# A change to a kernel

A Trainium2 kernel in Tile for eight cores. Each change is traced through the code before it is run; then its result is given, and at the end why.

## The inputs

From the reference program:

~~~python
D_MODEL = 1024
BATCH = 1
SEQ = 256
DEPTH = 1
HGRN_HEADS = 8
HGRN_DK = D_MODEL // HGRN_HEADS
HGRN_DV = D_MODEL // HGRN_HEADS
HGRN_CHUNK = 64
MOBA_HEADS = 8
MOBA_HD = D_MODEL // MOBA_HEADS
MOBA_BLOCK = 256
MOBA_TOPK = 3
MOBA_QCHUNK = 16
ROPE_THETA = 10000.0
D_FF = ((8 * D_MODEL + 3 * 256 - 1) // (3 * 256)) * 256
N_PROJ = 2 * HGRN_HEADS * HGRN_DK + 2 * HGRN_HEADS * HGRN_DV + 3 * MOBA_HEADS * MOBA_HD + 2 * D_MODEL
DN_ALPHA = (2.0 * DEPTH) ** 0.25
DN_BETA = (8.0 * DEPTH) ** -0.25
LN_EPS = 1e-5
RMS_EPS = 1e-6
kernel_name = 'hybrid_hgrn2_moba_deepnorm'
_drawn_inputs = setup_float32
def setup_float32(seed: int = 0) -> dict:
    key = jax.random.key(0)
    ks = jax.random.split(key, 16)
    def nrm(k, shape, scale):
        return jax.random.normal(k, shape, jnp.float32) * scale
    d_a = HGRN_HEADS * HGRN_DV
    d_b = MOBA_HEADS * MOBA_HD
    return {
        'x': nrm(ks[0], (BATCH, SEQ, D_MODEL), 1.0),
        'w_in': nrm(ks[1], (DEPTH, D_MODEL, N_PROJ), D_MODEL ** -0.5),
        'lb_logits': nrm(ks[2], (DEPTH + 1, HGRN_HEADS * HGRN_DK), 0.1),
        'hgrn_norm_w': 1.0 + nrm(ks[3], (DEPTH, d_a), 0.02),
        'w_branch_a': nrm(ks[4], (DEPTH, d_a, D_MODEL), d_a ** -0.5),
        'w_branch_b': nrm(ks[5], (DEPTH, d_b, D_MODEL), d_b ** -0.5),
        'b_gate': nrm(ks[6], (DEPTH, 2 * D_MODEL), 0.1),
        'w_out': nrm(ks[7], (DEPTH, D_MODEL, D_MODEL), D_MODEL ** -0.5 * DN_BETA),
        'ln1_w': 1.0 + nrm(ks[8], (DEPTH, D_MODEL), 0.02),
        'ln1_b': nrm(ks[9], (DEPTH, D_MODEL), 0.02),
        'w_ffn_in': nrm(ks[10], (DEPTH, D_MODEL, 2 * D_FF), D_MODEL ** -0.5),
        'w_ffn_down': nrm(ks[11], (DEPTH, D_FF, D_MODEL), D_FF ** -0.5 * DN_BETA),
        'ln2_w': 1.0 + nrm(ks[12], (DEPTH, D_MODEL), 0.02),
        'ln2_b': nrm(ks[13], (DEPTH, D_MODEL), 0.02),
    }
def setup_float32(seed=0):
    import zlib
    import numpy as np
    out = dict(_drawn_inputs(seed))
    spreads = {}
    factors = {'lb_logits': 8.0,
     'hgrn_norm_w': 24.97,
     'b_gate': 7.994,
     'ln1_w': 2.88,
     'ln1_b': 2.726,
     'ln2_w': 24.012,
     'ln2_b': 22.881,
     'w_branch_b': 3.19}
    for name, (base, spread) in spreads.items():
        noise = np.random.default_rng([zlib.crc32(name.encode()), seed]).standard_normal(out[name].shape)
        drawn = base * np.exp(spread * noise) if base else spread * noise
        out[name] = jnp.asarray(drawn.astype(out[name].dtype))
    for name, factor in factors.items():
        out[name] = (out[name] * factor).astype(out[name].dtype)
    return out
def setup_inputs():
    return {k: jnp.asarray(v).astype(jnp.bfloat16) for k, v in setup_float32(0).items()}
~~~

## The kernel

This version passes the check below.

~~~python
import numpy as np
import ml_dtypes
import concourse.bass as bass
import concourse.tile as tile
from concourse import mybir
from concourse.replica_groups import get_hbm_peer
BF = mybir.dt.bfloat16
F32 = mybir.dt.float32
A = mybir.AluOpType
AF = mybir.ActivationFunctionType
AX8 = ("core_a", "core_b", "hbm")
GROUP = [list(range(8))]
D = 1024
S = 256
NK = 8
FF = 2816
FC = FF // 8
ALPHA = 2.0 ** 0.25
LN_EPS = 1e-5
RMS_EPS = 1e-6
SCALE = 128 ** -0.5
LB_MIN = 5e-5
def input_shard_spec():
    return {
        "lb_logits": (None, AX8),
        "hgrn_norm_w": (None, AX8),
        "w_branch_a": (None, None, AX8),
        "w_branch_b": (None, None, AX8),
        "w_out": (None, None, AX8),
        "w_ffn_down": (None, AX8, None),
    }
def _rope_tables():
    half = 64
    inv = 10000.0 ** (-np.arange(half, dtype=np.float64) / half)
    ang = np.arange(S, dtype=np.float64)[None, :] * inv[:, None]
    c, s = np.cos(ang), np.sin(ang)
    t = np.concatenate([np.concatenate([c, c], 0), np.concatenate([-s, s], 0)], 1) * 128 ** -0.25
    return t.astype(ml_dtypes.bfloat16)
def _block_ones():
    i = np.arange(128) % 16
    return (i[:, None] == i[None, :]).astype(np.float32) / 1024
def kernel(tc: tile.TileContext, ins: dict, outs: list) -> None:
    nc = tc.nc
    V, SC, P, T, SY = nc.vector, nc.scalar, nc.gpsimd, nc.tensor, nc.sync
    out = outs[0]
    rope_d = nc.inline_tensor(_rope_tables(), name="rope_tab")
    bo_d = nc.inline_tensor(_block_ones(), name="blk_ones")
    with tc.sbuf_pool(name="sb", bufs=1) as sb, tc.psum_pool(name="ps", bufs=7) as pp, \
            tc.psum_pool(name="wp", bufs=1) as wpool:
        def tl(shape, dt, name):
            return sb.tile(shape, dt, name=name)
        def ps(name, dt=F32):
            n = 512 if dt == F32 else 1024
            return pp.tile([128, n], dt, name=name, tag="ps")
        xn = tl([128, 2, D], BF, "xn")
        xsrc = ins["x"][0].rearrange("(a p) d -> p a d", p=128)
        vrow = tl([19, 128], BF, "vrow")
        lrow = tl([2, 128], BF, "lrow")
        wz = tl([128, 512], BF, "wz")
        V.memset(wz[:], 0.0)
        rope = tl([128, 2, S], BF, "rope")
        SY.dma_start(out=rope[:], in_=rope_d[:, :].rearrange("p (c t) -> p c t", c=2))
        SY.dma_start(out=lrow[:], in_=ins["lb_logits"][:, :])
        for a in range(2):
            SC.dma_start(out=xn[:, a, :], in_=xsrc[:, a, :])
        pid = SY.partition_id()
        pid_p = P.partition_id()
        wr = ins["w_in"][0].rearrange("(k p) n -> p k n", p=128)
        G_HQ, G_HF, G_HI, G_HG, G_MQ, G_MK, G_MV, G_GA, G_GB = range(9)
        wt = {}
        pair, odd = (pid >> 1).with_bounds(max_val=3), pid & 1
        def load_group(g):
            t = tl([128, NK, 128], BF, f"w{g}")
            SY.dma_start(out=t[:], in_=wr[:, :, bass.ds(pid * 128 + g * 1024, 128)])
            wt[g] = t
        def load_pair(g0, g1):
            t = tl([128, NK, 256], BF, f"w{g0}")
            SY.dma_start(out=t[:], in_=wr[:, :, bass.ds(pair * 256 + odd * ((g1 - g0) * 1024) + g0 * 1024, 256)])
            wt[g0] = t
        def load_rows(r, v):
            SY.dma_start(out=vrow[r:r + v.shape[0], :], in_=v)
        def rows(nm):
            return ins[nm][0].rearrange("(r c) -> r c", c=128)
        load_group(G_HF)
        load_rows(0, rows("ln1_w"))
        load_pair(G_MQ, G_MK)
        load_rows(8, rows("ln1_b"))
        load_group(G_HQ)
        load_pair(G_HI, G_MV)
        load_rows(17, ins["b_gate"][0, bass.ds(pair * 256 + odd * 1024, 256)].rearrange("(a n) -> a n", a=2))
        load_rows(16, ins["hgrn_norm_w"][:, :])
        load_group(G_HG)
        wgate = tl([128, NK, 256], BF, "wgate")
        def load_gate(k0, k1):
            src = wr[:, k0:k1, bass.ds(pair * 256 + odd * 1024 + G_GA * 1024, 256)]
            SY.dma_start(out=wgate[:, k0:k1, :], in_=src)
        load_gate(0, 4)
        wb = {}
        def load_w(nm, gate):
            t = tl([128, NK, 128], BF, nm + "_t")
            if gate:
                gate(t[0:1, 0, 0:1])
            SY.dma_start(out=t[:], in_=ins[nm][0].rearrange("(p k) n -> p k n", k=NK))
            wb[nm] = t
        def v_gate(ap):
            V.memset(ap, 0.0)
        def s_gate(ap):
            SC.activation(ap, wz[0:1, 0:1], AF.Copy)
        wfi = tl([128, NK, 2, FC], BF, "wfi")
        wfd = tl([128, 3, D], BF, "wfd")
        bo = tl([128, 128], F32, "bo")
        lnv = tl([128, 4, 128], BF, "lnv")
        wfsrc = ins["w_ffn_in"][0].rearrange("(k p) n -> p k n", p=128)
        def load_wfi(k, n, eng=V):
            if eng is V:
                V.memset(wfi[0:1, k:k + n, 0, 0:1], 0.0)
            else:
                SC.activation(wfi[0:1, k:k + n, 0, 0:1], wz[0:1, 0:n].unsqueeze(2), AF.Copy)
            for i in range(k, k + n):
                SY.dma_start(out=wfi[:, i], in_=wfsrc[:, i, :].rearrange("p (j f) -> p j f", j=2)
                             [:, :, bass.ds(pid * FC, FC)])
        def load_wfi_half(k, j, gate=None):
            if gate:
                gate(wfi[0:1, k, j, 0:1])
            SY.dma_start(out=wfi[:, k, j, :], in_=wfsrc[:, k, j * FF:(j + 1) * FF][:, bass.ds(pid * FC, FC)])
        for j in range(2):
            load_wfi_half(2, j)
        def load_wfd():
            V.memset(wfd[0:1, 0, 0:1], 0.0)
            SY.dma_start(out=wfd[:, 0:2, :], in_=ins["w_ffn_down"][0, 0:256].rearrange("(k p) n -> p k n", p=128))
            V.memset(wfd[0:1, 2, 0:1], 0.0)
            SY.dma_start(out=wfd[0:96, 2, :], in_=ins["w_ffn_down"][0, 256:352])
        def load_tail():
            V.memset(bo[0:1, 0:1], 0.0)
            SY.dma_start(out=bo[:], in_=bo_d[:, :])
            for i, nm in enumerate(("ln1_w", "ln1_b", "ln2_w", "ln2_b")):
                v = ins[nm][0].rearrange("(j c) -> j c", c=128)
                V.memset(lnv[0:1, i, 0:1], 0.0)
                SY.dma_start(out=lnv[:, i, :], in_=v.unsqueeze(1).broadcast_to([8, 16, 128]))
        ident = tl([128, 128], BF, "ident")
        P.memset(ident[:], 1.0)
        P.affine_select(out=ident[:], in_=ident[:], compare_op=A.is_equal, fill=0.0, base=0,
                        pattern=[[-1, 128]], channel_multiplier=1)
        mneg = tl([128, 128], BF, "mneg")
        P.memset(mneg[:], 0.0)
        P.affine_select(out=mneg[:], in_=mneg[:], compare_op=A.is_ge, fill=-30000.0, base=0,
                        pattern=[[-1, 128]], channel_multiplier=1)
        m01 = tl([128, 128], BF, "m01")
        P.memset(m01[:], 1.0)
        P.affine_select(out=m01[:], in_=m01[:], compare_op=A.is_ge, fill=0.0, base=0,
                        pattern=[[1, 128]], channel_multiplier=-1)
        zrow = wz[0:1, 0:128]
        sel = tl([128, 240], BF, "sel")
        V.memset(sel[:], 0.0)
        V.tensor_copy(sel[:, 112:128], ident[:, 0:16])
        for r in range(1, NK):
            V.tensor_tensor(sel[:, 112:128], sel[:, 112:128], ident[:, 16 * r:16 * (r + 1)], A.add)
        kz, qz = [tl([128, 2, 8, 16], BF, n) for n in ("kz", "qz")]
        V.memset(kz[:, :, 4:8, :], 0.0)
        V.memset(qz[:, :, 0:4, :], 0.0)
        cst = tl([128, 8], F32, "cst")
        P.memset(cst[:, 0:1], 0.0)
        P.memset(cst[:, 1:2], LN_EPS)
        P.memset(cst[:, 2:3], -0.5)
        P.memset(cst[:, 3:4], RMS_EPS)
        P.memset(cst[:, 4:5], float(np.log(0.5)))
        xo = tl([128, 2, 128], BF, "xo")
        P.tensor_copy(xo[:], xn[:, :, bass.ds(pid_p * 128, 128)])
        a_hi = float(ml_dtypes.bfloat16(2 * ALPHA))
        al = [tl([128, 128], BF, f"al{i}") for i in range(2)]
        for t, v in zip(al, (a_hi, 2 * ALPHA - a_hi)):
            P.tensor_scalar(t[:], ident[:], v, None, A.mult)
        eps2 = tl([128, 2], F32, "eps2")
        P.memset(eps2[:], 0.0)
        P.memset(eps2[:, 1:2], LN_EPS * 128)
        H = range(2)
        yaA = [tl([128, NK, 128], BF, f"yaA{h}") for h in H]
        ybA = [tl([128, NK, 128], BF, f"ybA{h}") for h in H]
        gA = [tl([128, NK, 128], BF, f"gA{h}") for h in H]
        rA = [tl([128, NK, 128], BF, f"rA{h}") for h in H]
        stA = [tl([128, 6 * NK + 3], F32, f"stA{h}") for h in H]
        for t in stA:
            P.memset(t[:, 6 * NK:6 * NK + 2], 0.0)
            P.memset(t[:, 6 * NK + 2:6 * NK + 3], 4.0 * D * LN_EPS)
        rO = [tl([128, 128], BF, f"rO{h}") for h in H]
        pA = [tl([128, D], BF, f"pA{h}") for h in H]
        oA = [tl([128, D], BF, f"oA{h}") for h in H]
        QK, HV = [tl([128, 2, S], BF, n) for n in ("QK", "HV")]
        GG = [tl([128, 2, 128], BF, f"GG{h}") for h in H]
        shared = [t[:] for l in ((QK, HV), GG, yaA, ybA, gA, rA, rO, pA, oA) for t in l] + [t[:, 0:6 * NK] for t in stA]
        with tc.collective(replica_groups=GROUP, shared_outs=shared, sems=23) as cc:
            sems = list(cc.sems)
            def bcast(i, dst, src, wait=True, **kw):
                inc = cc.remote_dma_broadcast_einops(dst, src, remote_sem=sems[i], local_sem=sems[20], **kw)
                cc.wait_inc(sems[20], nc.gpsimd.remote_dma_broadcast_local_sem_inc, acquire_for_writing=[src])
                if wait:
                    cc.wait_inc(sems[i], inc, acquire=[dst])
            ET = mybir.EngineType
            def swap(i, dst, src):
                for arm in tc.SwitchCoreId([ET.Pool], n=128):
                    e = arm.logical % 2
                    peer = get_hbm_peer(arm.pa)
                    to = ((0x00ff, 1 - e, peer.peer_routing_id, peer.peer_pid),
                          (0xff00, e, arm.pa.rid, arm.pa.pnc))
                    cc.remote_dma_fused(
                        [bass.RemoteDMATransfer(
                            dma_engine_mask=m, srcs=[bass.Src(src[:, a, :])],
                            dsts=[bass.Dst(dst[:, e, :], rid=rid, pnc=pnc, write_sem=sems[i].sem)])
                            for m, a, rid, pnc in to], local_sem=sems[20])
                    cc.wait_inc(sems[20], 16, acquire_for_writing=[src[:]])
                cc.wait_inc(sems[i], 16, acquire=[dst[:]])
            man = tc.manual_schedule(engines={ET.PE, ET.Activation, ET.DVE, ET.Pool})
            man.__enter__()
            SC.preload_act_table_set("natural_log_exp_and_others")
            wps = wpool.tile([128, 512], F32, name="wps", tag="wp")
            def warm(n):
                for _ in range(n):
                    T.matmul(wps[:, 0:512], wz[:, 0:128], wz[:], start=True, stop=True)
            warm(6)
            xT = tl([128, NK, S], BF, "xT")
            for a in range(2):
                for q in range(2):
                    pt = ps(f"xt{a}{q}", BF)
                    for i in range(4):
                        k = 4 * q + i
                        T.transpose(pt[:, 128 * i:128 * (i + 1)], xn[:, a, 128 * k:128 * (k + 1)], ident[:])
                    dst = xT[:, 4 * q:4 * q + 4, 128 * a:128 * (a + 1)]
                    src = pt[:, 0:512].rearrange("p (k t) -> p k t", k=4)
                    if q == 0:
                        V.tensor_copy(dst, src)
                    else:
                        SC.activation(dst, src, AF.Copy)
            def projT(g, name, a=0):
                p = ps(name)
                for k in range(NK):
                    T.matmul(p[:, 0:S], wt[g][:, k, 128 * a:128 * (a + 1)], xT[:, k, :],
                             start=(k == 0), stop=(k == NK - 1))
                return p
            def projN(g, name, n=128):
                p = ps(name)
                for h in H:
                    for k in range(NK):
                        T.matmul(p[:, n * h:n * (h + 1)], xT[:, k, 128 * h:128 * (h + 1)], wt[g][:, k, :],
                                 start=(k == 0), stop=(k == NK - 1))
                return p
            pl = ps("pl", BF)
            T.transpose(pl[:, 0:2], lrow[:], ident[0:2, 0:2])
            lcol = tl([128, 2], F32, "lcol")
            V.tensor_copy(lcol[:], pl[:, 0:2])
            lt = tl([128, 8], F32, "lt")
            LD, LE, LP, LB, LBF, L1M = [slice(i, i + 1) for i in range(6)]
            V.tensor_tensor(lt[:, LD], lcol[:, 1:2], lcol[:, 0:1], A.subtract)
            V.tensor_scalar(lt[:, LD], lt[:, LD], 40.0, -40.0, A.min, A.max)
            SC.activation(lt[:, LE], lt[:, LD], AF.Exp)
            SC.activation(lt[:, LP], lt[:, LE], AF.Ln, bias=1.0)
            SC.activation(lt[:, LB], lt[:, LP], AF.Exp, scale=-1.0)
            p_hf = projT(G_HF, "p_hf")
            zc = tl([128, S], F32, "zc")
            V.tensor_scalar(zc[:], p_hf[:, 0:S], -40.0, None, A.max)
            V.tensor_scalar(lt[:, LBF], lt[:, LB], LB_MIN, None, A.max)
            V.tensor_tensor(lt[:, L1M], lt[:, LD], lt[:, LP], A.subtract)
            Ez = tl([128, S], F32, "Ez")
            SC.activation(Ez[:], zc[:], AF.Exp, scale=-1.0)
            l2 = tl([128, S], F32, "l2")
            SC.activation(l2[:], Ez[:], AF.Ln, scale=lt[:, LBF], bias=1.0)
            l1 = tl([128, S], F32, "l1")
            SC.activation(l1[:], Ez[:], AF.Ln, bias=1.0)
            SC.preload_act_table_set("exp_and_others")
            warm(3)
            p_qk0 = projT(G_MQ, "p_qk0", 0)
            p_qk = [p_qk0, [ps(f"p_qk1{u}") for u in H]]
            for u in H:
                for k in range(NK):
                    T.matmul(p_qk[1][u][:, 0:128], wt[G_MQ][:, k, 128:256], xT[:, k, 128 * u:128 * (u + 1)],
                             start=(k == 0), stop=(k == NK - 1))
            p_hq = projT(G_HQ, "p_hq")
            qkr = tl([128, 2, S], BF, "qkr")
            sw = tl([128, 2, S], BF, "sw")
            t0, t1 = [tl([128, 2, S], BF, f"qk_{i}") for i in range(2)]
            def qk_src(a, u):
                return (p_qk[0][:, 0:S], slice(0, S)) if a == 0 else \
                    (p_qk[1][u][:, 0:128], slice(128 * u, 128 * (u + 1)))
            def rope_swap(a, u=0):
                p, ts = qk_src(a, u)
                SC.activation(sw[64:128, a, ts], p[0:64], AF.Copy)
                SC.activation(sw[0:64, a, ts], p[64:128], AF.Copy)
            def rope_t0(a, u=0):
                p, ts = qk_src(a, u)
                V.tensor_tensor(t0[:, a, ts], p, rope[:, 0, ts], A.mult)
            def rope_t1(a):
                V.tensor_tensor(t1[:, a, :], sw[:, a, :], rope[:, 1, :], A.mult)
            def rope_add(a):
                V.tensor_tensor(qkr[:, a, :], t0[:, a, :], t1[:, a, :], A.add)
            rope_t0(0)
            G = tl([128, S], F32, "G")
            V.tensor_tensor_scan(G[:], l2[:], l1[:], 0.0, A.add, A.subtract)
            w1 = tl([128, S], F32, "w1")
            P.tensor_tensor(w1[:], zc[:], l1[:], A.add)
            Gv = G[:].rearrange("p (b s) -> p b s", s=16)
            aC = tl([128, S], F32, "aC")
            aCv = aC[:].rearrange("p (b s) -> p b s", s=16)
            rope_t0(1, 0)
            rope_t0(1, 1)
            V.tensor_tensor(aCv, Gv, Gv[:, :, 7:8].broadcast_to([128, 16, 16]), A.subtract)
            Mc = Gv[:, :, 7]
            ca = tl([128, 56], F32, "ca")
            M2 = Mc.rearrange("p (m u) -> p m u", u=2)
            M4 = Mc.rearrange("p (m u) -> p m u", u=4)
            M8 = Mc.rearrange("p (m u) -> p m u", u=8)
            c4 = lambda o: ca[:, o:o + 8].rearrange("p (m u) -> p m u", u=2)
            c8 = lambda o: ca[:, o:o + 8].rearrange("p (m u) -> p m u", u=4)
            kg = tl([128, S], F32, "kg")
            V.tensor_tensor(kg[:], w1[:], aC[:], A.add)
            P.tensor_tensor(ca[:, 0:8], M2[:, :, 1], M2[:, :, 0], A.subtract)
            P.tensor_tensor(c8(32), M8[:, :, 4:8], M8[:, :, 3:4].broadcast_to([128, 2, 4]), A.subtract)
            P.tensor_tensor(ca[:, 40:48], Mc[:, 7:8].broadcast_to([128, 8]), Mc[:, 0:8], A.subtract)
            P.tensor_tensor(ca[:, 48:56], Mc[:, 8:16], Mc[:, 7:8].broadcast_to([128, 8]), A.subtract)
            P.tensor_tensor(c4(8), M4[:, :, 1:2].broadcast_to([128, 4, 2]), M4[:, :, 0:2], A.subtract)
            P.tensor_tensor(c4(16), M4[:, :, 2:4], M4[:, :, 1:2].broadcast_to([128, 4, 2]), A.subtract)
            P.tensor_tensor(c8(24), M8[:, :, 3:4].broadcast_to([128, 2, 4]), M8[:, :, 0:4], A.subtract)
            rope_swap(0)
            rope_swap(1, 0)
            rope_swap(1, 1)
            cf = tl([128, 56], F32, "cf")
            SC.activation(cf[:], ca[:], AF.Exp)
            KC = tl([128, S], BF, "KC")
            SC.activation(KC[:], kg[:], AF.Exp, scale=-1.0, bias=lt[:, L1M])
            tq = tl([128, S], F32, "tq")
            SC.activation(tq[:], p_hq[:, 0:S], AF.Tanh, scale=0.5)
            eC = tl([128, S], BF, "eC")
            SC.activation(eC[:], aC[:], AF.Exp, bias=cst[:, 4:5])
            rope_t1(0)
            rope_add(0)
            rope_t1(1)
            V.memset(wgate[0:1, 4, 0:1], 0.0)
            load_gate(4, 8)
            load_wfi_half(3, 0)
            rope_add(1)
            q1 = tl([128, S], BF, "q1")
            V.scalar_tensor_tensor(q1[:], tq[:], 1.0, p_hq[:, 0:S], A.add, A.mult)
            hvl = tl([128, 2, S], BF, "hvl")
            p_hv = [ps(f"p_hv{h}") for h in H]
            for h in H:
                for k in range(NK):
                    T.matmul(p_hv[h][:, 0:S], xT[:, k, 128 * h:128 * (h + 1)], wt[G_HI][:, k, :],
                             start=(k == 0), stop=(k == NK - 1))
            def hv_copy(h):
                src = p_hv[h][:, 0:S].rearrange("p (a c) -> p a c", a=2)
                SC.activation(hvl[:, :, 128 * h:128 * (h + 1)], src, AF.Copy)
            for h in H:
                hv_copy(h)
            QC = tl([128, S], BF, "QC")
            V.tensor_tensor(QC[:], q1[:], eC[:], A.mult)
            load_wfi_half(3, 1, v_gate)
            KB = tl([128, 8, 2, 16], BF, "KB")
            KC2 = KC[:].rearrange("p (m u s) -> p m u s", u=2, s=16)
            V.tensor_copy(KB[:, :, 1, :], KC2[:, :, 1, :])
            def lvl(src, b, first, off, name, eng=V, t=None):
                n = 128 // b
                u = b // 16
                t = t or tl([128, n, u, 16], BF, name)[:]
                sv = src[:].rearrange("p (m w u s) -> p m w u s", w=2, u=u, s=16)
                eng.tensor_tensor(t, sv[:, :, 0 if first else 1],
                                  cf[:, off:off + n * u].rearrange("p (m u) -> p m u", u=u)
                                  .unsqueeze(3).broadcast_to([128, n, u, 16]), A.mult)
                return t.rearrange("p m u s -> p (m u s)") if b != 64 else None
            swap(17, QK, qkr)
            qr, kr = QK[:, 0, :], QK[:, 1, :]
            lvl(KC, 64, True, 24, "K64", P, kz[:, :, 0:4, :])
            V.tensor_tensor(KB[:, :, 0, :], KC2[:, :, 0, :],
                            cf[:, 0:8].unsqueeze(2).broadcast_to([128, 8, 16]), A.mult)
            K32 = lvl(KC, 32, True, 8, "K32", P)
            Q32 = lvl(QC, 32, False, 16, "Q32")
            lvl(QC, 64, False, 32, "Q64", P, qz[:, :, 4:8, :])
            swap(18, HV, hvl)
            load_w("w_branch_b", s_gate)
            load_w("w_branch_a", s_gate)
            K128 = lvl(KC, 128, True, 40, "K128", P)
            Q128 = lvl(QC, 128, False, 48, "Q128", P)
            KBf = KB[:].rearrange("p m u s -> p m (u s)")
            hv, mv = [HV[:, j, :].rearrange("p (h c) -> p h c", h=2) for j in range(2)]
            def hgrn_scores(h, a_ps=None):
                a_ps = a_ps or ps(f"a{h}")
                ze = [t[:, h].rearrange("p u s -> p (u s)") for t in (kz, qz)]
                T.matmul(a_ps[:, 0:128], wz[:, 0:128], wz[:, 0:128], start=True, stop=False)
                for b in range(2):
                    o = 32 * (2 * h + b)
                    T.matmul(a_ps[64 * b:64 * b + 32, 64 * b + 32:64 * b + 64], K32[:, o:o + 32], Q32[:, o:o + 32],
                             start=False, stop=False)
                for b in range(4):
                    m = 4 * h + b
                    t0 = 128 * h + 32 * b
                    T.matmul(a_ps[32 * b:32 * b + 16, 32 * b:32 * b + 16], KC[:, t0:t0 + 16], QC[:, t0:t0 + 16],
                             start=False, stop=False)
                    T.matmul(a_ps[32 * b:32 * b + 32, 32 * b + 16:32 * b + 32], KBf[:, m, :],
                             QC[:, t0 + 16:t0 + 32], start=False, stop=False)
                T.matmul(a_ps[:, 0:128], *ze, start=False, stop=True)
                return a_ps
            def hgrn_mask(h, a_ps):
                aT = tl([128, 128], BF, f"aT{h}")
                V.tensor_tensor(aT[:], a_ps[:, 0:128], m01[:], A.mult)
                return aT
            def hgrn_eps(h):
                o_ps = ps(f"o{h}")
                V.memset(o_ps[:, 128:129], (RMS_EPS * 128) ** 0.5)
                return o_ps
            def hgrn_mm(h, o_ps, aT, aT2):
                if h:
                    T.matmul(o_ps[:, 0:128], aT2[:], hv[:, 0, :], start=True, stop=False)
                T.matmul(o_ps[:, 0:128], aT[:], hv[:, h, :], start=(h == 0), stop=True)
            def hgrn_sq(h, o_ps):
                st = tl([128, 4], F32, f"rst{h}")
                sq = tl([128, 129], BF, f"rsq{h}")
                SC.activation(sq[:], o_ps[:, 0:129], AF.Square, scale=2 * 128 ** -0.5, accum_out=st[:, 0:1])
                P.tensor_tensor(st[:, 1:2], st[:, 0:1], cst[:, 2:3], A.pow)
                return st
            def diag(col, name):
                t = tl([128, 128], BF, name)
                V.tensor_scalar(t[:], ident[:], col, None, A.mult)
                return t
            def hgrn_u(h, o_ps, hgs):
                u = tl([128, 128], BF, f"u{h}")
                V.tensor_tensor(u[:], o_ps[:, 0:128], hgs[:], A.mult)
                return u
            def hgrn_send(h, u, dg):
                yt = ps(f"yt{h}")
                T.matmul(yt[:, 0:128], u[:], dg[:], start=True, stop=True)
                yT = tl([128, 128], BF, f"yaT{h}")
                V.tensor_scalar(yT[:], yt[:, 0:128], vcol[:, 16:17], None, A.mult)
                bcast(2 * h + 1, yaA[h][:], yT[:], repeat="R (a k) t -> S (R a) k t", sizes=dict(k=8))
            def att_scores(h):
                n = 128 * (h + 1)
                s_ps = ps(f"s{h}")
                T.matmul(s_ps[:, 0:n], qr[:, 128 * h:128 * (h + 1)], kr[:, 0:n], start=True, stop=False)
                T.matmul(s_ps[:, n - 128:n], ident[:], mneg[:], start=False, stop=True)
                return s_ps
            def att_max(h, s_ps):
                sm = tl([128, 4], F32, f"sm{h}")
                V.reduce_max(sm[:, 0:1], s_ps[:, 0:128 * (h + 1)], axis=mybir.AxisListType.X, negate=True)
                return sm
            def att_exp(h, s_ps, sm):
                n = 128 * (h + 1)
                pr = tl([128, n], BF, f"pr{h}")
                SC.activation(pr[:], s_ps[:, 0:n], AF.Exp, bias=sm[:, 0:1], accum_out=sm[:, 2:3])
                return pr, sm
            def att_tr(h, pr, dg, pt=None):
                n = 128 * (h + 1)
                pt = pt or ps(f"pt{h}")
                for j in range(h + 1):
                    T.matmul(pt[:, 128 * j:128 * (j + 1)], pr[:, 128 * j:128 * (j + 1)], dg[:], start=True, stop=True)
                pT = tl([128, n], BF, f"pT{h}")
                V.tensor_copy(pT[:], pt[:, 0:n])
                return pT
            def att_diag(h, sm):
                V.reciprocal(sm[:, 3:4], sm[:, 2:3])
                return diag(sm[:, 3:4], f"dp{h}")
            y_ps = [None, None]
            def att_mm(h, pT):
                y_ps[h] = ps(f"yb{h}")
                for j in range(h + 1):
                    T.matmul(y_ps[h][:, 0:128], mv[:, j, :], pT[:, 128 * j:128 * (j + 1)],
                             start=(j == 0), stop=(j == h))
            def att_send(h):
                yT = tl([128, 128], BF, f"ybT{h}")
                V.tensor_copy(yT[:], y_ps[h][:, 0:128])
                bcast(2 * h, ybA[h][:], yT[:], repeat="R (a k) t -> S (R a) k t", sizes=dict(k=8))
            def merge_mm(h, j):
                w, y = ((wb["w_branch_a"], yaA[h]), (wb["w_branch_b"], ybA[h]))[j]
                z = ps(f"z{j}{h}")
                for k in range(NK):
                    T.matmul(z[:, 0:128], w[:, k, :], y[:, k, :], start=(k == 0), stop=(k == NK - 1))
                return z
            m_ = {}
            def merge_mul(h, j, z):
                m_[h, j] = tl([128, 128], BF, f"m{j}{h}")
                V.scalar_tensor_tensor(m_[h, j][:], GG[h][:, j, :], 1.0, z[:, 0:128], A.add, A.mult)
            def merge_send(h):
                g = tl([128, 128], BF, f"g{h}")
                V.tensor_tensor(g[:], m_[h, 0][:], m_[h, 1][:], A.add)
                bcast(4 + h, gA[h][:], g[:], repeat="R (a k) t -> S (R a) k t", sizes=dict(k=8))
            p_hg = [None, None]
            hgs = [tl([128, 128], F32, f"hgs{h}") for h in H]
            th = [tl([128, 128], F32, f"th{h}") for h in H]
            def hg_mm(h):
                p_hg[h] = ps(f"p_hg{h}")
                for k in range(NK):
                    T.matmul(p_hg[h][:, 0:128], xT[:, k, 128 * h:128 * (h + 1)], wt[G_HG][:, k, :],
                             start=(k == 0), stop=(k == NK - 1))
                SC.activation(th[h][:], p_hg[h][:, 0:128], AF.Tanh, scale=0.5)
                if h == 0:
                    load_wfi_half(7, 0, s_gate)
            def hg_mul(h):
                V.scalar_tensor_tensor(hgs[h][:], th[h][:], 1.0, p_hg[h][:, 0:128], A.add, A.mult)
            p_g = [wps, None]
            vgb = tl([128, 2], F32, "vgb")
            def gate_mm(h, a, k0, k1):
                dst = p_g[h][:, 128 * a:128 * (a + 1)]
                for k in range(k0, k1):
                    T.matmul(dst, wgate[:, k, 128 * a:128 * (a + 1)], xT[:, k, 128 * h:128 * (h + 1)],
                             start=(k == 0), stop=(k == NK - 1))
            ggl = [tl([128, 2, 128], BF, f"ggl{h}") for h in H]
            def gate_send(h):
                for a in range(2):
                    SC.activation(ggl[h][:, a, :], p_g[h][:, 128 * a:128 * (a + 1)], AF.Tanh, scale=0.5,
                                  bias=vgb[:, a:a + 1])
                    if (h, a) == (1, 0):
                        load_wfi(1, 1, SC)
            o0 = hgrn_eps(0)
            s0 = att_scores(0)
            s1 = att_scores(1)
            sm0 = att_max(0, s0)
            e0 = att_exp(0, s0, sm0)
            sm1 = att_max(1, s1)
            e1 = att_exp(1, s1, sm1)
            a0 = hgrn_scores(0)
            hg_mm(0)
            V.reciprocal(e0[1][:, 3:4], e0[1][:, 2:3])
            aT0 = hgrn_mask(0, a0)
            dp0 = diag(e0[1][:, 3:4], "dp0")
            a1 = ps("a1")
            pv = ps("pv", BF)
            hgrn_mm(0, o0, aT0, None)
            pT0 = att_tr(0, e0[0], dp0)
            rsq0 = hgrn_sq(0, o0)
            load_wfi(0, 1, SC)
            hg_mul(0)
            gate_mm(0, 0, 0, 4)
            att_mm(0, pT0)
            att_send(0)
            u0 = hgrn_u(0, o0, hgs[0])
            gate_mm(0, 0, 4, 8)
            T.transpose(pv[:, 0:19], vrow[:], ident[0:19, 0:19])
            vcol = tl([128, 17], F32, "vcol")
            SC.activation(vcol[:, 0:8], pv[:, 0:8], AF.Copy, scale=-1.0)
            SC.activation(vcol[:, 8:17], pv[:, 8:17], AF.Copy)
            SC.activation(vgb[:], pv[:, 17:19], AF.Copy, scale=0.5)
            dg0 = diag(rsq0[:, 1:2], "dg0")
            dp1 = att_diag(1, e1[1])
            o1 = hgrn_eps(1)
            a2 = ps("a2")
            pt1 = ps("pt1")
            gate_mm(0, 1, 0, 4)
            hgrn_send(0, u0, dg0)
            gate_mm(0, 1, 4, 8)
            gate_send(0)
            load_w("w_out", s_gate)
            swap(19, GG[0], ggl[0])
            hgrn_scores(1, a1)
            T.matmul(a2[:, 0:128], K128, Q128, start=True, stop=True)
            aT2 = tl([128, 128], BF, "aT2")
            SC.activation(aT2[:], a2[:, 0:128], AF.Copy)
            aT1 = hgrn_mask(1, a1)
            pT1 = att_tr(1, e1[0], dp1, pt1)
            hg_mm(1)
            hgrn_mm(1, o1, aT1, aT2)
            rsq1 = hgrn_sq(1, o1)
            att_mm(1, pT1)
            att_send(1)
            hg_mul(1)
            load_wfi_half(7, 1, v_gate)
            u1 = hgrn_u(1, o1, hgs[1])
            zb, za = merge_mm(0, 1), merge_mm(0, 0)
            merge_mul(0, 1, zb)
            dg1 = diag(rsq1[:, 1:2], "dg1")
            merge_mul(0, 0, za)
            p_g[1] = wps
            gate_mm(1, 0, 0, 8)
            merge_send(0)
            hgrn_send(1, u1, dg1)
            gate_mm(1, 1, 0, 8)
            gate_send(1)
            SC.preload_act_table_set("silu_and_others")
            swap(16, GG[1], ggl[1])
            wo = wb["w_out"]
            rN = [tl([128, 128], BF, f"rN{h}") for h in H]
            def mix_mm(h):
                rn = ps(f"rn{h}")
                for i in range(2):
                    T.matmul(rn[:, 0:128], al[i][:], xo[:, h, :], start=(i == 0), stop=False)
                for k in range(NK):
                    T.matmul(rn[:, 0:128], gA[h][:, k, :], wo[:, k, :], start=False, stop=(k == NK - 1))
                return rn
            def mix(h, rn):
                st = tl([128, 6], F32, f"pst{h}")
                V.bn_stats(out=st[:], in_=rn[:, 0:128])
                bcast(8 + h, stA[h][:, 0:6 * NK].rearrange("p (r f) -> p r f", f=6), st[:], repeat="R p f -> S p R f")
                V.tensor_scalar(rN[h][:], rn[:, 0:128], -1.0, None, A.mult)
                bcast(6 + h, rA[h][:], rN[h][:], repeat="R p c -> S p R c")
            def ln1_stats(h):
                o = tl([128, 3], F32, f"ln1{h}")
                V.bn_aggr(out=o[:, 0:2], in_=stA[h][:])
                P.tensor_tensor(o[:, 2:3], o[:, 1:2], cst[:, 2:3], A.pow)
                return o[:, 0:1], o[:, 2:3]
            def center(eng, dst, src, o):
                eng.tensor_scalar(dst, src, *o, A.add, A.mult)
            xh = [tl([128, 128], BF, f"xh{h}") for h in H]
            def send_own(h):
                bcast(10, rO[h][:], xh[h][:], rearrange="R (S p) c -> S (R p) c", wait=False)
                if h:
                    cc.wait_inc(sems[10], 32, acquire=[t[:] for t in rO])
            def ffn_mm(h, x, k0, k1, hp=None, js=range(2)):
                hp = hp or [ps(f"h{j}{h}") for j in range(2)]
                for i in range(k0, k1):
                    k = KO[h][i]
                    for j in js:
                        T.matmul(hp[j][:, 0:FC], x[:, k, :], wfi[:, k, j, :], start=(i == 0), stop=(i == NK - 1))
                return hp
            KO = ((0, 1, 2, 3, 7, 4, 5, 6), (0, 1, 7, 6, 2, 3, 4, 5))
            def ffn_act(h, hp):
                s = tl([128, FC], BF, f"fs{h}")
                SC.activation(s[:], hp[0][:, 0:FC], AF.Silu)
                act = tl([128, FC], BF, f"act{h}")
                V.tensor_tensor(act[:], hp[1][:, 0:FC], s[:], A.mult)
                return act
            def ffn_tr(h, act, dve=False):
                at = ps(f"at{h}", BF)
                T.transpose(at[:, 0:128], act[:, 0:128], ident[:])
                T.transpose(at[:, 128:256], act[:, 128:256], ident[:])
                T.transpose(at[0:96, 256:384], act[:, 256:352], ident[:])
                aT = tl([128, 3, 128], BF, f"actT{h}")
                V.tensor_copy(aT[:, 0:2, :], at[:, 0:256].rearrange("p (f t) -> p f t", f=2))
                if dve:
                    V.tensor_copy(aT[0:96, 2, :], at[0:96, 256:384])
                else:
                    SC.activation(aT[0:96, 2, :], at[0:96, 256:384], AF.Copy)
                return aT
            def ffn_down(aT, dps, c0, f0=0, f1=3):
                w = 512 // len(dps)
                for f in range(f0, f1):
                    kk = 128 if f < 2 else 96
                    for u, dp in enumerate(dps):
                        T.matmul(dp[:, 0:w], aT[0:kk, f, :], wfd[0:kk, f, c0 + w * u:c0 + w * (u + 1)],
                                 start=(f == 0), stop=(f == 2))
            parts = [tl([128, D], BF, f"part{h}") for h in H]
            def part_send(h, sem, c0, c1, wait=True):
                bcast(sem, pA[h][:, c0:c1], parts[h][:, c0:c1], rearrange="R (S p) c -> S (R p) c", wait=wait)
            x1o = [tl([128, 128], F32, f"x1o{h}") for h in H]
            def own_w(h):
                V.scalar_tensor_tensor(x1o[h][:], rO[h][:], -1.0, lnv[:, 0, :], A.mult, A.mult)
            def own_b(h):
                V.tensor_tensor(x1o[h][:], x1o[h][:], lnv[:, 1, :], A.add)
            yp, z, fst = {}, {}, {}
            def final_sum(h):
                yp[h] = ps(f"yp{h}")
                for j in range(NK):
                    T.matmul(yp[h][:, 0:128], sel[:, 112 - 16 * j:240 - 16 * j], pA[h][:, 128 * j:128 * (j + 1)],
                             start=(j == 0), stop=(j == NK - 1))
            def final_res(h):
                z[h] = tl([128, 128], F32, f"z2{h}")
                fst[h] = tl([128, 2], F32, f"fst{h}")
                V.scalar_tensor_tensor(z[h][:], x1o[h][:], ALPHA, yp[h][:, 0:128], A.mult, A.add,
                                       accum_out=fst[h][:, 0:1])
            def final_sq(h):
                sq = tl([128, 128], BF, f"fsq{h}")
                V.scalar_tensor_tensor(sq[:], z[h][:], 1.0, z[h][:], A.mult, A.mult, accum_out=fst[h][:, 1:2])
            def final_stat(h):
                T.matmul(bp[h][:, 0:2], bo[:], fst[h][:], start=False, stop=True)
            fob = [tl([128, 128], BF, f"fob{h}") for h in H]
            fo = [tl([128, 128], F32, f"fo{h}") for h in H]
            fl = [tl([128, 4], F32, f"fln{h}") for h in H]
            def final_ln(h):
                o = fl[h]
                V.tensor_scalar(o[:, 1:2], bp[h][:, 0:1], bp[h][:, 0:1], bp[h][:, 1:2], A.mult, A.subtract)
                SC.activation(o[:, 3:4], o[:, 1:2], AF.Ln, scale=-1.0)
                SC.activation(o[:, 2:3], o[:, 3:4], AF.Exp, scale=-0.5)
            def final_mul(h):
                V.scalar_tensor_tensor(fo[h][:], z[h][:], bp[h][:, 0:1], lnv[:, 2, :], A.subtract, A.mult)
            def final_out(h):
                ob = fob[h]
                V.scalar_tensor_tensor(ob[:], fo[h][:], fl[h][:, 2:3], lnv[:, 3, :], A.mult, A.add)
                n = h + 1
                for i, sem in enumerate(((14,), (15, 11))[h]):
                    q, c = slice(128 // n * i, 128 // n * (i + 1)), slice(D // n * i, D // n * (i + 1))
                    bcast(sem, oA[h][:, c], ob[q, :], repeat="R (j p) c -> S (R p) (j c)", sizes=dict(j=NK // n))
                    SY.dma_start(out=out[0, 128 * h:128 * (h + 1), c], in_=oA[h][:, c])
            zb = merge_mm(1, 1)
            mix(0, mix_mm(0))
            za = merge_mm(1, 0)
            merge_mul(1, 1, zb)
            merge_mul(1, 0, za)
            merge_send(1)
            load_wfi(4, 3)
            warm(4)
            so0 = ln1_stats(0)
            xn1 = [tl([128, NK, 128], BF, f"xn1{h}") for h in H]
            x1T = [tl([128, NK, 128], BF, f"x1T{h}") for h in H]
            xt = {}
            def x1n(h, k, so, eng=V):
                center(eng, xn1[h][:, k:k + 2, :], rA[h][:, k:k + 2, :], so)
            def x1tr(h, *ks):
                for k in ks:
                    T.transpose(xt[h, k], xn1[h][:, k, :], ident[:])
            def x1t(h, k):
                dst, w, b = x1T[h][:, k, :], vcol[:, k:k + 1], vcol[:, 8 + k:9 + k]
                if k % 2:
                    SC.activation(dst, xt[h, k], AF.Identity, scale=w, bias=b)
                else:
                    V.tensor_scalar(dst, xt[h, k], w, b, A.mult, A.add)
            xtb = [ps(f"xtb{i}", BF) for i in range(4)]
            for h in H:
                for k in range(NK):
                    xt[h, k] = xtb[(0, 1, 0, 1, 2, 3, 2, 3)[k]][:, 0:128]
            x1n(0, 0, so0)
            x1n(0, 6, so0, P)
            x1n(0, 2, so0)
            x1tr(0, 0, 1)
            rn1 = mix_mm(1)
            hp0 = [ps(f"h{j}0") for j in range(2)]
            hp1 = [rn1, wps]
            x1t(0, 1)
            x1t(0, 0)
            x1n(0, 4, so0)
            mix(1, rn1)
            load_wfd()
            ffn_mm(0, x1T[0], 0, 1, hp0)
            x1tr(0, 2, 3)
            x1t(0, 3)
            x1t(0, 2)
            ffn_mm(0, x1T[0], 1, 2, hp0)
            x1tr(0, 6, 7)
            x1t(0, 7)
            x1t(0, 6)
            so1 = ln1_stats(1)
            ffn_mm(0, x1T[0], 2, 3, hp0)
            x1tr(0, 4, 5)
            x1t(0, 5)
            x1t(0, 4)
            ffn_mm(0, x1T[0], 3, 6, hp0)
            x1n(1, 0, so1)
            x1n(1, 6, so1, P)
            x1tr(1, 0, 1)
            x1n(1, 2, so1)
            load_tail()
            x1t(1, 1)
            x1t(1, 0)
            ffn_mm(0, x1T[0], 6, 7, hp0)
            x1tr(1, 6, 7)
            x1t(1, 7)
            x1t(1, 6)
            x1n(1, 4, so1)
            ffn_mm(0, x1T[0], 7, 8, hp0)
            x1tr(1, 2, 3)
            x1t(1, 3)
            x1t(1, 2)
            act0 = ffn_act(0, hp0)
            ffn_mm(1, x1T[1], 0, 2, hp1)
            x1tr(1, 4, 5)
            x1t(1, 5)
            x1t(1, 4)
            for h, so in ((0, so0), (1, so1)):
                center(P, xh[h][:], rN[h][:], so)
                send_own(h)
            ffn_mm(1, x1T[1], 2, 4, hp1)
            aT0 = ffn_tr(0, act0)
            ffn_mm(1, x1T[1], 4, 6, hp1)
            ffn_mm(1, x1T[1], 6, 8, hp1, (0,))
            ffn_mm(1, x1T[1], 6, 8, hp1, (1,))
            s1 = tl([128, FC], BF, "fs1")
            act1 = tl([128, FC], BF, "act1")
            at1 = ps("at1", BF)
            aT1 = tl([128, 3, 128], BF, "actT1")
            CS = (slice(0, 256), slice(256, FC))
            SC.activation(s1[:], hp1[0][:, 0:FC], AF.Silu)
            dn0 = ps("dn0")
            ffn_down(aT0, [dn0], 0)
            for c in CS:
                V.tensor_tensor(act1[:, c], hp1[1][:, c], s1[:, c], A.mult)
            SC.activation(parts[0][:, 0:512], dn0[:, 0:512], AF.Copy)
            part_send(0, 12, 0, 512, wait=False)
            dn0b = [ps(f"dn0b{u}") for u in range(2)]
            ffn_down(aT0, dn0b, 512, 0, 1)
            for f in range(2):
                T.transpose(at1[:, 128 * f:128 * (f + 1)], act1[:, 128 * f:128 * (f + 1)], ident[:])
            V.tensor_copy(aT1[:, 0:2, :], at1[:, 0:256].rearrange("p (f t) -> p f t", f=2))
            at1b = ps("at1b", BF)
            T.transpose(at1b[0:96, 0:128], act1[:, 256:352], ident[:])
            V.tensor_copy(aT1[0:96, 2, :], at1b[0:96, 0:128])
            own_w(0)
            own_w(1)
            ffn_down(aT0, dn0b, 512, 1, 3)
            SC.activation(parts[0][:, 512:768], dn0b[0][:, 0:256], AF.Copy)
            V.tensor_copy(parts[0][:, 768:1024], dn0b[1][:, 0:256])
            part_send(0, 12, 512, 1024, wait=False)
            cc.wait_inc(sems[12], 32, acquire=[pA[0][:]])
            for n in range(2):
                for u in range(2):
                    dp = ps(f"dp{n}{u}1")
                    for f in range(3):
                        kk = 128 if f < 2 else 96
                        T.matmul(dp[:, 0:256], aT1[0:kk, f, :],
                                 wfd[0:kk, f, 512 * n + 256 * u:512 * n + 256 * (u + 1)],
                                 start=(f == 0), stop=(f == 2))
                    c0 = 512 * n + 256 * u
                    dst = parts[1][:, c0:c0 + 256]
                    if u == 0:
                        V.tensor_copy(dst, dp[:, 0:256])
                    else:
                        SC.activation(dst, dp[:, 0:256], AF.Copy)
                    if n:
                        part_send(1, 21 + u, c0, c0 + 256)
                if n == 0:
                    part_send(1, 13, 0, 512)
                    own_b(0)
                    own_b(1)
            SC.preload_act_table_set("natural_log_exp_and_others")
            bp = [ps(f"bp2{h}") for h in H]
            final_sum(0)
            for h in H:
                T.matmul(bp[h][:, 0:2], bo[:], eps2[:], start=True, stop=False)
            final_res(0)
            final_sq(0)
            final_sum(1)
            final_stat(0)
            final_res(1)
            final_ln(0)
            final_sq(1)
            final_stat(1)
            final_mul(0)
            final_out(0)
            final_ln(1)
            final_mul(1)
            final_out(1)
            P.memset(fob[1][64:65, 0:1], 0.0)
            man.__exit__(None, None, None)
~~~

## The check

Each version is built for the chip and then run in the instruction-level simulator with its race detector on. The run must end, and the outputs must be finite and agree with the reference within bounds. A version can fail by a data race, a semaphore race, a deadlock, NaN or inf, wrong values, a read of memory that it has not written, or a refusal by the build. The simulator fills memory that was never written with NaN and refuses most reads of bytes that still belong to an earlier tile. Tile gives a tile its slot at its first write; tiles of one tag take their slots in the order in which the code first writes them, while other ready work may be reordered; a deadlock over slots is found when the kernel is built.

## Change 1, to the kernel above

~~~diff
--- before.py
+++ after.py
@@ -170,9 +170,11 @@
         al = [tl([128, 128], BF, f"al{i}") for i in range(2)]
         for t, v in zip(al, (a_hi, 2 * ALPHA - a_hi)):
             P.tensor_scalar(t[:], ident[:], v, None, A.mult)
-        eps2 = tl([128, 2], F32, "eps2")
-        P.memset(eps2[:], 0.0)
-        P.memset(eps2[:, 1:2], LN_EPS * 128)
+        e_hi = float(ml_dtypes.bfloat16(LN_EPS))
+        epsr = tl([1, 2, 2], BF, "epsr")
+        P.memset(epsr[:], 0.0)
+        P.memset(epsr[:, 0, 1:2], e_hi)
+        P.memset(epsr[:, 1, 1:2], LN_EPS - e_hi)
         H = range(2)
         yaA = [tl([128, NK, 128], BF, f"yaA{h}") for h in H]
         ybA = [tl([128, NK, 128], BF, f"ybA{h}") for h in H]
@@ -188,7 +190,7 @@
         QK, HV = [tl([128, 2, S], BF, n) for n in ("QK", "HV")]
         GG = [tl([128, 2, 128], BF, f"GG{h}") for h in H]
         shared = [t[:] for l in ((QK, HV), GG, yaA, ybA, gA, rA, rO, pA, oA) for t in l] + [t[:, 0:6 * NK] for t in stA]
-        with tc.collective(replica_groups=GROUP, shared_outs=shared, sems=23) as cc:
+        with tc.collective(replica_groups=GROUP, shared_outs=shared, sems=25) as cc:
             sems = list(cc.sems)
             def bcast(i, dst, src, wait=True, **kw):
                 inc = cc.remote_dma_broadcast_einops(dst, src, remote_sem=sems[i], local_sem=sems[20], **kw)
@@ -472,7 +474,7 @@
                 return z
             m_ = {}
             def merge_mul(h, j, z):
-                m_[h, j] = tl([128, 128], BF, f"m{j}{h}")
+                m_[h, j] = tl([128, 128], BF, f"mg{j}{h}")
                 V.scalar_tensor_tensor(m_[h, j][:], GG[h][:, j, :], 1.0, z[:, 0:128], A.add, A.mult)
             def merge_send(h):
                 g = tl([128, 128], BF, f"g{h}")
@@ -632,8 +634,8 @@
                         T.matmul(dp[:, 0:w], aT[0:kk, f, :], wfd[0:kk, f, c0 + w * u:c0 + w * (u + 1)],
                                  start=(f == 0), stop=(f == 2))
             parts = [tl([128, D], BF, f"part{h}") for h in H]
-            def part_send(h, sem, c0, c1, wait=True):
-                bcast(sem, pA[h][:, c0:c1], parts[h][:, c0:c1], rearrange="R (S p) c -> S (R p) c", wait=wait)
+            def part_send(h, sem, c0, c1):
+                bcast(sem, pA[h][:, c0:c1], parts[h][:, c0:c1], rearrange="R (S p) c -> S (R p) c")
             x1o = [tl([128, 128], F32, f"x1o{h}") for h in H]
             def own_w(h):
                 V.scalar_tensor_tensor(x1o[h][:], rO[h][:], -1.0, lnv[:, 0, :], A.mult, A.mult)
@@ -668,10 +670,9 @@
             def final_out(h):
                 ob = fob[h]
                 V.scalar_tensor_tensor(ob[:], fo[h][:], fl[h][:, 2:3], lnv[:, 3, :], A.mult, A.add)
-                n = h + 1
-                for i, sem in enumerate(((14,), (15, 11))[h]):
-                    q, c = slice(128 // n * i, 128 // n * (i + 1)), slice(D // n * i, D // n * (i + 1))
-                    bcast(sem, oA[h][:, c], ob[q, :], repeat="R (j p) c -> S (R p) (j c)", sizes=dict(j=NK // n))
+                for i, sem in enumerate(((14, 24), (15, 11))[h]):
+                    q, c = slice(64 * i, 64 * (i + 1)), slice(512 * i, 512 * (i + 1))
+                    bcast(sem, oA[h][:, c], ob[q, :], repeat="R (j p) c -> S (R p) (j c)", sizes=dict(j=4))
                     SY.dma_start(out=out[0, 128 * h:128 * (h + 1), c], in_=oA[h][:, c])
             zb = merge_mm(1, 1)
             mix(0, mix_mm(0))
@@ -766,7 +767,7 @@
             for c in CS:
                 V.tensor_tensor(act1[:, c], hp1[1][:, c], s1[:, c], A.mult)
             SC.activation(parts[0][:, 0:512], dn0[:, 0:512], AF.Copy)
-            part_send(0, 12, 0, 512, wait=False)
+            part_send(0, 12, 0, 512)
             dn0b = [ps(f"dn0b{u}") for u in range(2)]
             ffn_down(aT0, dn0b, 512, 0, 1)
             for f in range(2):
@@ -780,44 +781,42 @@
             ffn_down(aT0, dn0b, 512, 1, 3)
             SC.activation(parts[0][:, 512:768], dn0b[0][:, 0:256], AF.Copy)
             V.tensor_copy(parts[0][:, 768:1024], dn0b[1][:, 0:256])
-            part_send(0, 12, 512, 1024, wait=False)
-            cc.wait_inc(sems[12], 32, acquire=[pA[0][:]])
-            for n in range(2):
-                for u in range(2):
-                    dp = ps(f"dp{n}{u}1")
-                    for f in range(3):
-                        kk = 128 if f < 2 else 96
-                        T.matmul(dp[:, 0:256], aT1[0:kk, f, :],
-                                 wfd[0:kk, f, 512 * n + 256 * u:512 * n + 256 * (u + 1)],
-                                 start=(f == 0), stop=(f == 2))
-                    c0 = 512 * n + 256 * u
-                    dst = parts[1][:, c0:c0 + 256]
-                    if u == 0:
-                        V.tensor_copy(dst, dp[:, 0:256])
-                    else:
-                        SC.activation(dst, dp[:, 0:256], AF.Copy)
-                    if n:
-                        part_send(1, 21 + u, c0, c0 + 256)
-                if n == 0:
+            part_send(0, 23, 512, 1024)
+            for c0, w, eng in ((0, 256, V), (256, 256, SC), (512, 256, V), (768, 128, V), (896, 128, SC)):
+                dp = ps(f"dp{c0}")
+                for f in range(3):
+                    kk = 128 if f < 2 else 96
+                    T.matmul(dp[:, 0:w], aT1[0:kk, f, :], wfd[0:kk, f, c0:c0 + w], start=(f == 0), stop=(f == 2))
+                dst = parts[1][:, c0:c0 + w]
+                if eng is V:
+                    V.tensor_copy(dst, dp[:, 0:w])
+                else:
+                    SC.activation(dst, dp[:, 0:w], AF.Copy)
+                if c0 == 256:
                     part_send(1, 13, 0, 512)
                     own_b(0)
                     own_b(1)
+                if c0 == 512:
+                    part_send(1, 21, 512, 768)
+                if c0 == 896:
+                    part_send(1, 22, 768, 1024)
             SC.preload_act_table_set("natural_log_exp_and_others")
             bp = [ps(f"bp2{h}") for h in H]
+            for h in H:
+                for i in range(2):
+                    T.matmul(bp[h][:, 0:2], m01[0:1, :], epsr[:, i, :], start=(i == 0), stop=False)
             final_sum(0)
-            for h in H:
-                T.matmul(bp[h][:, 0:2], bo[:], eps2[:], start=True, stop=False)
             final_res(0)
             final_sq(0)
             final_sum(1)
             final_stat(0)
             final_res(1)
+            final_sq(1)
             final_ln(0)
-            final_sq(1)
+            final_mul(0)
             final_stat(1)
-            final_mul(0)
+            final_ln(1)
             final_out(0)
-            final_ln(1)
             final_mul(1)
             final_out(1)
             P.memset(fob[1][64:65, 0:1], 0.0)
~~~

### Trace

1. The hunks in order.
 - `eps2` [128,2] F32 is replaced by `epsr` [1,2,2] BF, with `LN_EPS` split into `e_hi` and a remainder.
 - `sems=23` becomes `sems=25`, so indices 23 and 24 are new.
 - The SBUF name in `merge_mul` goes from `m{j}{h}` to `mg{j}{h}`.
 - `part_send` loses `wait`.
 - `final_out` splits both halves in two; h=0 uses semaphores 14 and 24.
 - The first send of `parts[0]` waits on sem 12. The second moves to sem 23, and the joint wait for 32 goes.
 - The four `dp` PSUM tiles become five: widths 256, 256, 256, 128, 128, tag "ps".
 - `bp` is started by two K=1 matmuls from `m01` and `epsr`, ahead of `final_sum(0)`.
 - The tail is reordered: `final_sq(1)`, `final_ln(0)`, `final_mul(0)`, `final_stat(1)`, `final_ln(1)`, `final_out(0)`.

2. The values of `epsr`. `P.memset(epsr[:], 0.0)` writes all 4 elements of partition 0. Then [0,1] gets `e_hi` and [1,1] gets the remainder, so column 0 is zero in both rows. A bf16 start 2 bytes into the tile is legal: the Trainium skill's SBUF page requires only a multiple of the element size. All writes are Pool writes to SBUF, made before the manual schedule.

3. What is `m01[0:1, :]`? The select keeps 1.0 where `-p + j >= 0`; for p = 0 every j in 0..127 qualifies, so row 0 is all ones. As stationary operand it is [1,128] against moving [1,2], giving [128,2]. Each partition then holds (0, e_hi + remainder), about (0, 1e-5).
 The old form gave 8 matching rows × 1e-5 × 128 / 1024 = 1e-5. Values agree to bf16-remainder accuracy. Both operands are BF, both start at partition 0, and output is F32 in PSUM, so no low-precision accumulation arises.

4. Does `m01` still hold the mask at that late read? In the old code `merge_mul(1, 0, za)` made `f"m{j}{h}"` = "m01", the mask's own name in a pool with `bufs=1`. A late mask read beside that name would meet the merge tile's slot. The rename yields mg00, mg10, mg01, mg11. No other SBUF name starts with "mg", and none but the mask's is now "m01", so nothing takes the mask's slot. The rename adds 256 bytes per partition; the big tiles (weights about 50 KiB, gathered and partial buffers about 40 KiB) leave far more than that below 208 KiB.

5. Accumulation flags in `bp`. For each h: i=0 start=True, i=1 start=False stop=False, then `final_stat` start=False stop=True. Per the Trainium skill's PSUM page, `first_mm` clears the bits over the whole bank and written quadrants, and later matmuls add where bits are set. Could another group clear them between? `bp20`, `bp21`, `yp0` and `yp1` are separate tiles of [128,512] F32, one bank each, so the starts in `final_sum` clear only their own banks. The K=1 pair shares one row tile; K=128 `final_stat` comes after 16 other matmuls and waits for the statistics. The page's collision warning concerns different row tiles of one tiling mode, and MATMULs complete in program order by the TensorE page. Closed.

6. Slots of tag "ps", 7 of them. First-write order in the tail: dn0, dn0b0, dn0b1, at1, at1b, dp0, dp256, dp512, dp768, dp896, bp20, bp21, yp0, yp1.
 - First trip: dp0 follows at1b. At most dn0, dn0b0, dn0b1, at1 and at1b still await evacuation, and their copies stand earlier in the V and SC streams.
 - Middle, dp512: older dp tiles are drained by V (dp0) and SC (dp256), with no PE work between.
 - Last: bp20, bp21, yp0 and yp1 are live together, four slots; the other three hold at most dp tiles whose copies depend on no later PE instruction.
 V's `own_b` calls precede the dp512 copy and need `rO` and `lnv`. The `rO` wait on sem 10 stands earlier in Pool order and peers send it before any part. No cycle.

7. The name "dp0" now also belongs to a PSUM tile, while `diag(..., "dp0")` made an SBUF tile of that name. They lie in different pools, and the PSUM one carries `tag="ps"`, so no slot is shared. The Python variable `dp0` is not rebound. The old kernel made two tiles named "m01" in one pool, so a repeated name alone did not stop that build. A small doubt about cross-pool names remains.

8. Columns of `parts[1]`: trips give 0–256, 256–512, 512–768, 768–896, 896–1024. Sends: after c0=256, 0–512 on sem 13; after 512, 512–768 on 21; after 896, 768–1024 on 22. Each send follows writers of exactly its columns. The `wfd` slices end at 896+128 = 1024. All of `pA[1]` is acquired.

9. Semaphores of `parts[0]`. Formerly two sends on 12 met one wait for 32, which puts 16 on each. Now send one waits its own `inc` on 12, acquiring `pA[0][:, 0:512]`; send two waits on 23, acquiring 512–1024. Together they cover what the removed wait acquired, before `final_sum(0)`. Can two increments satisfy one wait? Indices 12, 23, 24 each carry one send. Index 20 is waited after every send, in Pool order.
 Can the earlier wait deadlock across cores? Every core issues its sem-12 send before waiting on 12, and the source copy needs only `dn0`. Peers therefore always get there. It only delays the second send.

10. `final_out(0)`: i=0 takes rows 0–63 into columns 0–511, i=1 rows 64–127 into 512–1023. With j=4, 64 source rows split 4×16; the destination is 8×16 = 128 rows by 4×128 = 512 columns. Partition 16j+p of `ob` holds column block j by `sel` and the part layout, so i=0 carries blocks 0–3 and i=1 blocks 4–7. Each output DMA reads the slice its own bcast acquired. Semaphores 14 and 24 are distinct, and both exist with 25.

11. The tail order. PE: bp starts, sum0, sum1, stat0, stat1. V: res0, sq0, res1, sq1, ln0, mul0, ln1, out0, mul1, out1. V's res1 needs sum1, which needs only `pA[1]`. ln0 needs stat0, which needs sq0. stat1 needs sq1, ahead of ln0 on V. ln1 needs stat1. SC runs Ln0, Exp0, Ln1, Exp1 after the table preload; `out0` reads `fl[0][:, 2:3]` from Exp0. All edges point backward, and `bp[0]` is read by V while PE works in `bp[1]`, another bank.

12. Weighing. No fault was found. The riskiest new access is the late read of `m01[0:1, :]`, closed by `f"mg{j}{h}"`, which keeps the merge tile off the mask's slot. Next is the split wait on 12 and 23, whose two acquires cover all of `pA[0]`. Residual doubt is in builder limits on the semaphore count and repeated names. The forecast is a pass.

Verdict before the run: it passes the check (chance of passing: 88 in 100).

### Result

The version passed the check.

## Why change 1 passed

A near version deadlocked:

~~~text
concourse.bass_interp.DeadlockException: Deadlock detected!
Tile m01_1712 (needed by I-1713, InstTensorScalarPtr from kernel.py::478) is waiting for a slot of tag 'm01' (without tag= or offset=, a tile's tag is its name) of pool 'sb' (bufs=1); all of that tag's slots are held by m01_147.
If the tiles on a line above must be live at the same time, raise bufs= for their tag or give some of them another tag.
Core 0, ins I-1715, InstTensorTensor from kernel.py::481 deadlocked waiting for instruction I-1713, InstTensorScalarPtr from kernel.py::478 to complete in instruction I-1715
[cut]
~~~

From that version to this one:

~~~diff
--- before.py
+++ after.py
@@ -475,5 +475,5 @@
             m_ = {}
             def merge_mul(h, j, z):
-                m_[h, j] = tl([128, 128], BF, f"m{j}{h}")
+                m_[h, j] = tl([128, 128], BF, f"mg{j}{h}")
                 V.scalar_tensor_tensor(m_[h, j][:], GG[h][:, j, :], 1.0, z[:, 0:128], A.add, A.mult)
             def merge_send(h):
~~~

The place most exposed is the new late read of the mask in the tail: `T.matmul(bp[h][:, 0:2], m01[0:1, :], epsr[:, i, :], ...)`. Pool `sb` has `bufs=1`, and by the message a tile's tag is its name when none is given. In the near version `f"m{j}{h}"` with h=1, j=0 gave the merge tile the name `m01`, the mask's own tag with one slot.

That version's message says `m01_1712`, needed by I-1713, waits for the slot of tag `m01`, held by `m01_147`; I-1715, an InstTensorTensor, waits for I-1713. Their lines, 478 and 481, are those of `merge_mul` and of the add in `merge_send`. The slot frees only after the mask's last reader, now the `bp` matmul. That matmul stands in the tail, behind matmuls that need the merge result, so it cannot run first: a cycle.

`f"mg{j}{h}"` gives the merge tile its own tag, and the only line that differs removes the cycle. With the mask kept, row 0 of `m01` is all ones, so `bp` is seeded with about (0, 1e-5) in each partition, and `final_stat` adds to it.

The earlier kernel also had both names, but there the mask's last read was in `hgrn_mask(1, a1)`, before `merge_mul(1, 0, za)`, so the slot was free in time.

On a chip. No chip run of this version is shown, and a pass in the simulator leaves that open.

The trace in hindsight. The forecast was right. Step 4 decided it.
Step 4, "weights about 50 KiB": the weight tiles sum to about 41 KiB (14 projections, 4 gate, 6 branch and out, 11 `wfi`, 6 `wfd`), and the "about 40 KiB" of gathered and partial buffers to about 32.
Step 6, "wait on sem 10 stands earlier in Pool order", and step 9, "It only delays the second send": `cc.wait_inc` by default executes nothing and holds no engine; later accesses of the acquired buffers wait. So the wait on 12 does not delay the second send. For the same reason step 9's "Index 20 is waited after every send, in Pool order" is wrong in its last words: that wait is declared after every send but itself holds no engine; later writes of the sent source wait for it.
Step 11, "needs only `pA[1]`": `final_sum` also reads `sel`.
The pass settles the doubts about repeated names and the semaphore count.

To carry over. When a change adds a late read of an early tile in a pool with bufs=1, expand every formatted tile name, here `f"m{j}{h}"`, and check that none yields that tile's tag between its write and the new last read.
